# A change to a kernel

A Trainium2 kernel in raw Bass. Each change is traced through the code before it is run; then its result is given, and at the end why.

## The inputs

From the reference program:

~~~python
D_MODEL = 1024
BATCH = 1
SEQ = 256
DEPTH = 1
SSM_HEADS = 16
SSM_HEAD_DIM = 64
SSM_WIDTH = SSM_HEADS * SSM_HEAD_DIM
SSM_GROUPS = 2
SSM_STATE = 128
CONV_WIDTH = 4
CHUNK = 128
CONV_DIM = SSM_WIDTH + 2 * SSM_GROUPS * SSM_STATE
ATT_HEADS = 16
ATT_HEAD_DIM = 64
ATT_WIDTH = ATT_HEADS * ATT_HEAD_DIM
Q_BLOCK = 128
MIX_WIDTH = SSM_WIDTH + ATT_WIDTH
D_FF = 4 * D_MODEL
SPLITS = [SSM_WIDTH,
          SSM_WIDTH + CONV_DIM,
          SSM_WIDTH + CONV_DIM + SSM_HEADS,
          SSM_WIDTH + CONV_DIM + SSM_HEADS + ATT_WIDTH,
          SSM_WIDTH + CONV_DIM + SSM_HEADS + 2 * ATT_WIDTH,
          SSM_WIDTH + CONV_DIM + SSM_HEADS + 3 * ATT_WIDTH]
IN_COLS = SPLITS[-1] + ATT_HEADS
DEEPNORM_ALPHA = (2.0 * DEPTH) ** 0.25
DEEPNORM_BETA = (8.0 * DEPTH) ** -0.25
LN_EPS = 1e-5
RMS_EPS = 1e-5
DEPTH_2 = 2
N_MIXERS = 4
N_MEM = 256
EPS = 1e-6
NEG = -1e30
D_FF_2 = ((8 * D_MODEL // 3 + 255) // 256) * 256
POOL_WINDOWS = (2, 4, 8, 16)
NSA_HEADS = 16
def setup_inputs(seed=0):
    out = dict(first_inputs(seed))
    for name, value in second_inputs(seed + 1).items():
        if name != "x":
            out[name + "_2"] = value
    return out
def setup_inputs(seed=0):
    import zlib
    import numpy as np
    out = dict(_drawn_inputs(seed))
    spreads = {}
    factors = {'b_ada': 3.237,
     'conv_b': 8.0,
     'ssm_norm_w': 3.103,
     'attn_norm_w': 3.121,
     'ln1_b': 5.349,
     'ln2_b': 5.633,
     'ffn1_norm_2': 5.324,
     'mix_norm_2': 3.997,
     'xattn_norm_2': 8.0,
     'mem_norm_2': 8.0,
     'ffn2_norm_2': 6.377,
     'pool_b_2': 3.204,
     'nsa_cmp_pos_2': 2.68,
     'final_norm_2': 2.804}
    for name, (base, spread) in spreads.items():
        noise = np.random.default_rng([zlib.crc32(name.encode()), seed]).standard_normal(out[name].shape)
        drawn = base * np.exp(spread * noise) if base else spread * noise
        out[name] = __import__('jax').numpy.asarray(drawn.astype(out[name].dtype))
    for name, factor in factors.items():
        out[name] = (out[name] * factor).astype(out[name].dtype)
    return out
~~~

## The kernel

This version passes the check below. Parts that the changes do not touch are left out, as marked.

~~~python
from contextlib import ExitStack
import concourse.bass as bass
from concourse import mybir
F32 = mybir.dt.float32
F32R = mybir.dt.float32r
ACT = mybir.ActivationFunctionType
ALU = mybir.AluOpType
AX = mybir.AxisListType
P = 128
S = 256
D = 1024
KC = D // P
# ... lines 13 to 24 left out
AHEAD = 2
# ... lines 26 to 29 left out
_WIDTHS = [("b_ada", 48), ("conv_w", 48), ("conv_b", 12), ("ssm_w", 8), ("attn_w", 8),
# ... lines 31 to 40 left out
STAGES = (_XMEM(0) + [("dtf", 1, 256), ("xbc", 6, SLOT), ("z", 4, SLOT), ("q", 4, SLOT),
                      ("k", 4, SLOT), ("v", 4, SLOT), ("wouta", 4, SLOT), ("woutb", 4, SLOT),
# ... lines 43 to 48 left out
MOD_SLOTS, MOD_FIRST = 24, 8
_FAMILIES = {
# ... lines 51 to 57 left out
    "mix": ([("ssmt", 1), ("foxt", 1), ("xa0t", 1), ("nsat", 1), ("xa1t", 1)],
            {"y": 1, "tr": 4, "tev": 4, "hi": 8, "lo": 8}),
# ... lines 60 to 72 left out
class Stage:
    def __init__(self, name, slots, size, n0, j0):
        self.name, self.slots, self.size, self.n0, self.j0 = name, slots, size, n0, j0
def plan():
    out, n, j = {}, 0, 0
    for name, slots, size in STAGES:
        out[name] = Stage(name, slots, size, n, j)
        n += slots
        if name == "pool":
            j += 4
        else:
            j += slots // 2 if name[:3] == "cmp" or name[0] == "f" and "out" in name else slots
    return out
def build(nc, w, xT_d, memT_d, par_d, rows_d, cond_d, out_d):
    st = plan()
    split_order = [(s, k) for s in st.values() for k in range(s.slots)]
    mem_kv = nc.dram_tensor("mem_kv", (2, P, KC * S), F32).ap()
    ctx = ExitStack()
    with ctx:
# ... lines 92 to 100 left out
        x_hi = sb("x_hi", [P, KC, S], F32R)
        x_lo = sb("x_lo", [P, KC, S], F32R)
# ... lines 103 to 159 left out
        hid_hi = place("hid_hi", [P, 32, S], F32R, 0)
        hid_lo = place("hid_lo", [P, 32, S], F32R, 32)
# ... lines 162 to 174 left out
        Y = place("Y", [P, 2, D], F32, 56)
# ... lines 176 to 179 left out
        qT = place("qT", [P, KC, S], F32, 16)
        kT = place("kT", [P, KC, S], F32, 24)
# ... lines 182 to 191 left out
        Xv = place("Xv", [P, 2, D], F32, 8)
# ... lines 193 to 201 left out
        G = [pb(f"G{b}") for b in range(2)]
# ... lines 203 to 206 left out
        def q(name):
            key = SHARED[name][0] if name in SHARED else name.replace(".", "_")
            if key not in sems:
                sems[key] = sem(key)
            return sems[key]
        def nth(name, count):
            return (SHARED[name][1] if name in SHARED else 0) + count
# ... lines 214 to 217 left out
        s_ev = [sem(f"s_ev{b}") for b in range(2)]
# ... lines 219 to 222 left out
        s_out = sem("s_out")
        def mod_buffer(k):
            if k < MOD_FIRST:
# ... lines 226 to 231 stand in the diff
            return par[:, COL[name] + k:COL[name] + k + 1]
        def bc(ap, shape):
            return ap.broadcast_to(shape)
# ... lines 235 to 241 left out
        def taken(eng, j, i=0, groups=4):
            eng.wait_ge(s_ev[j % 2], j // 2 + 1 + i * (groups // 2))
# ... lines 244 to 246 left out
        def tiles2(bank):
            return bank[:, :].rearrange("p (f c) -> p f c", f=2)
# ... lines 249 to 252 left out
        def _(sp):
# ... lines 254 to 262 left out
            for s in st.values():
                turns = s.slots // RING
                if s.name == "dtf":
                    all_taken(sp, st["xv0"].j0)
                    sp.dma_start(mem_kv[0], kT[:]).then_inc(s_spill, 16)
                if s.name == "xo0":
# ... lines 269 to 271 left out
                    sp.dma_start(Xv[:], mem_kv[1]).then_inc(s_back, 16)
# ... lines 273 to 276 left out
                for slot in range(turns * RING if turns >= 2 else 0, s.slots):
# ... lines 278 to 288 left out
        def _(pe):
# ... lines 290 to 294 left out
            def slot_begins(s, slot, j, i, groups):
                pe.wait_ge(s_lo, s.n0 + slot + 1 + i * RING)
                if j is not None and j >= 2:
                    pe.wait_ge(s_ev[j % 2], j // 2 + i * (groups // 2))
            def gemm_a(s, slot, j, x_h, x_l, kn=KC, nf=2, k0=0, start=True, stop=True, cols=S,
                       ready=None, i=0, groups=4):
                n = s.n0 + slot
                slot_begins(s, slot, j if start else None, i, groups)
                wh = w_hi[n % RING][:, 0:kn * nf * P].rearrange("p (k f c) -> p k f c", k=kn, f=nf)
                wl = w_lo[n % RING][:, 0:kn * nf * P].rearrange("p (k f c) -> p k f c", k=kn, f=nf)
                for f in range(nf):
                    for k in range(kn):
                        if ready and f == 0:
                            pe.wait_ge(q(ready), nth(ready, k + 1))
                        last = mm3(G[j % 2][:, f * S:f * S + cols], wh[:, k, f, :], wl[:, k, f, :],
                                   x_h[:, k0 + k, 0:cols], x_l[:, k0 + k, 0:cols],
                                   start and k == 0, stop and k == kn - 1)
                last.then_inc(s_mm, 1)
            def gemm_b(s, slot, j, x_h, x_l, width=256, ready=None, k0=0):
                n = s.n0 + slot
                slot_begins(s, slot, j, 0, 4)
                wh = w_hi[n % RING][:, 0:KC * width].rearrange("p (k c) -> p k c", k=KC)
                wl = w_lo[n % RING][:, 0:KC * width].rearrange("p (k c) -> p k c", k=KC)
                for t in range(2):
                    for k in range(KC):
                        if ready and t == 0:
                            pe.wait_ge(q(ready), nth(ready, k + 1))
                        tk = slice(t * P, t * P + P)
                        last = mm3(G[j % 2][:, t * width:(t + 1) * width], x_h[:, k0 + k, tk], x_l[:, k0 + k, tk],
                                   wh[:, k, :], wl[:, k, :], k == 0, k == KC - 1)
# ... lines 325 to 331 stand in the diff
                    slot_begins(s, slot, j, 0, 4)
                wh = w_hi[n % RING][:, :].rearrange("p (k c) -> p k c", k=KC)
                wl = w_lo[n % RING][:, :].rearrange("p (k c) -> p k c", k=KC)
                for both in range(part * each, (part + 1) * each):
# ... lines 336 to 339 left out
                    if tokens_first:
                        last = mm3(G[j % 2][:, f * S:(f + 1) * S], x_h[:, k, c], x_l[:, k, c],
                                   wh[:, k, :], wl[:, k, :], k == 0, k == KC - 1)
                    else:
                        last = mm3(G[j % 2][:, f * S:(f + 1) * S], wh[:, k, c], wl[:, k, c],
                                   x_h[:, k, :], x_l[:, k, :], k == 0, k == KC - 1)
                if part == SHARE - 1:
# ... lines 347 to 361 left out
            def transposes(name, src):
                pe.wait_ge(q(name + ".y"), nth(name + ".y", 1))
                for b in range(4):
                    if b >= 2:
                        pe.wait_ge(q(name + ".tev"), nth(name + ".tev", b - 1))
                    for f in range(2):
                        for t in range(2):
                            ft = 2 * b + f
                            last = nc.tensor.transpose(T[b % 2][:, f * S + t * P:f * S + t * P + P],
                                                       src[:, t, ft * P:(ft + 1) * P], ident[:])
                    last.then_inc(q(name + ".tr"), 1)
# ... lines 373 to 412 left out
            for slot in range(4):
                gemm_a(st["xk0"], slot, st["xk0"].j0 + slot, mh, ml, ready="mem0.lo" if slot == 0 else None)
            for slot in range(4):
                gemm_b(st["xv0"], slot, st["xv0"].j0 + slot, mh, ml)
            gemm_b(st["dtf"], 0, st["dtf"].j0, x_hi, x_lo, width=32, ready="h0.lo")
            for slot in range(6):
                gemm_a(st["xbc"], slot, st["xbc"].j0 + slot, x_hi, x_lo)
            def z_slot(slot):
                gemm_b(st["z"], slot, st["z"].j0 + slot, x_hi, x_lo)
# ... lines 422 to 447 left out
            def chunk_states():
# ... lines 449 to 451 left out
                for g in range(2):
                    mm(G[g][:, :], BT[:, g, :], xce[:, g * 512:(g + 1) * 512], start=True, stop=True)\
# ... lines 454 to 458 left out
            for u in range(9):
# ... lines 460 to 474 left out
                        last = mm(O[g][:, (4 * hq + k) * HD:(4 * hq + k + 1) * HD], E[v % 2][:, k, :],
                                  xc[:, c, h * HD:(h + 1) * HD], start=True, stop=True)
                    last.then_inc(q("ssm.ydiag"), 1)
                if u == 2:
# ... lines 479 to 487 stand in the diff
                gemm_b(st["v"], slot, st["v"].j0 + slot, x_hi, x_lo)
            def qk_fox(h, t, bank):
                half = slice((h % 2) * HD, (h % 2 + 1) * HD)
                if t == 0:
                    pe.wait_ge(q("fox.rb"), h + 1)
                    mm(bank[:, 0:P], U[:], RB[h % 2][:, 0:P], start=True, stop=False)
                    return mm(bank[:, 0:P], qT[half, h // 2, 0:P], kT[half, h // 2, 0:P], start=False, stop=True)
                mm(bank[:, 0:S], U[:], RB[h % 2][:, P:3 * P], start=True, stop=False)
                mm(bank[:, 0:P], ones[:], RB[h % 2][:, 0:P], start=False, stop=False)
                return mm(bank[:, 0:S], qT[half, h // 2, P:S], kT[half, h // 2, :], start=False, stop=True)
# ... lines 498 to 503 stand in the diff
                gemm_a(s, slot, s.j0 + slot, hid_hi, hid_lo, k0=8, ready="foxt.lo" if slot == 0 else None)
            mean("wout", L[0])
            mean8("wout", L[1], "wout.sq8")
            def ffn_in(s, ready, after_first=None):
                gemm_a(s, 0, s.j0, x_hi, x_lo, ready=ready)
                if after_first:
                    after_first()
                for slot in range(1, 4):
                    gemm_a(s, slot, s.j0 + slot, x_hi, x_lo)
                turns = s.slots // RING - 1
                with pe.Fori(0, turns) as i:
                    for slot in range(4, 8):
                        gemm_a(s, slot, s.j0 + slot, x_hi, x_lo, i=i)
                for slot in range(4 + 4 * turns, s.slots):
                    gemm_a(s, slot, s.j0 + slot, x_hi, x_lo)
            def ffn_out(s, hidden, chunks, per_slot):
                kn = chunks // 2
                def tile_of(g, i=0, first=False):
                    for part in range(2):
                        if first:
                            pe.wait_ge(q(hidden), nth(hidden, (part + 1) * kn // per_slot))
                        gemm_a(s, 2 * g + part, s.j0 + g, hid_hi, hid_lo, kn=kn, nf=1, k0=part * kn,
                               start=part == 0, stop=part == 1, i=i, groups=2)
# ... lines 527 to 538 left out
            def xattn(l, before):
                name = f"xa{l}"
                j = {x: st[f"x{x}{l}"].j0 for x in "qo"}
                for slot in range(4):
                    gemm_a(st[f"xq{l}"], slot, j["q"] + slot, x_hi, x_lo,
# ... lines 544 to 549 left out
                def qk(h, t, bank):
                    for c in range(2):
                        last = mm(bank[:, 0:S], qT[:, 2 * h + c, t * P:(t + 1) * P], Xk[:, 2 * h + c, :],
                                  start=c == 0, stop=c == 1)
                    return last
                attention(name, XH, 256, lambda t: S, qk, lambda h, c: Xv[:, c, h * 256:(h + 1) * 256])
                transposes(name + "t", AO)
                for slot in range(4):
                    gemm_a(st[f"xo{l}"], slot, j["o"] + slot, hid_hi, hid_lo,
# ... lines 559 to 563 left out
            for g in range(4):
                j = s.j0 + g
                pe.wait_ge(s_ev[j % 2], j // 2)
# ... lines 567 to 569 left out
                for f in range(2):
                    for k in range(2):
                        last = mm3(G[j % 2][:, f * S:(f + 1) * S], wh[:, g, k, f, :], wl[:, g, k, f, :],
                                   x_hi[:, 2 * g + k, :], x_lo[:, 2 * g + k, :], k == 0, k == 1)
# ... lines 574 to 577 left out
            for slot in range(4):
                gemm_a(st["nq"], slot, st["nq"].j0 + slot, x_hi, x_lo,
# ... lines 580 to 582 left out
            for name in ("nkc", "nvc", "nks", "nkw"):
                gemm_a(st[name], 0, st[name].j0, x_hi, x_lo)
            for name, width in (("nvs", 256), ("nvw", 256), ("ng", 48)):
                gemm_b(st[name], 0, st[name].j0, x_hi, x_lo, width=width)
            for b, name in enumerate(("cmpk", "cmpv")):
                pe.wait_ge(q("nsa.bk"), b + 1)
                for slot in range(2):
# ... lines 590 to 594 left out
                    for k in range(KC):
                        last = mm3(G[s.j0 % 2][0:GB, 0:256], bk_hi[b][:, KC * slot + k, :], bk_lo[b][:, KC * slot + k, :],
# ... lines 597 to 615 left out
            for t in range(2):
                for h in range(H):
                    half = slice((h % 2) * HD, (h % 2 + 1) * HD)
                    mm((L, G)[t][h % 2][:, h // 2 * NCMP:(h // 2 + 1) * NCMP], qT[half, h // 2, t * P:(t + 1) * P],
# ... lines 620 to 627 left out
            for t in range(2):
                pe.wait_ge(q("nc.pt"), t + 1)
                for half in range(2):
                    mm((O, G)[t][half][:, :], PT[t][0:HB, half, :], VB[0:HB, :], start=True, stop=True)\
                        .then_inc(q("nc.pv"), 1)
            def qk_nsa(keys_of):
                def f(h, t, bank):
                    half = slice((h % 2) * HD, (h % 2 + 1) * HD)
                    k = keys_of(half, h // 4, t)
                    return mm(bank[:, 0:k.shape[-1]], qT[half, h // 2, t * P:(t + 1) * P], k, start=True, stop=True)
                return f
            pe.wait_ge(q("nc.o"), 4)
            attention("ns", H, HD, lambda t: P * (t + 1), qk_nsa(lambda hf, g, t: ksd[hf, g, 0:P * (t + 1)]),
                      lambda h, c: vs[:, c, (h // 4) * HD:(h // 4 + 1) * HD],
                      lambda step: share(st["xk1"], step, x_hi, x_lo, ready="mem1.lo"))
            pe.wait_ge(q("ns.o"), nth("ns.o", 4))
# ... lines 644 to 649 stand in the diff
                       ready="nsat.lo" if slot == 0 else None)
            xattn(1, "no")
            ffn(1, 2, "xo1")
            mean("f2out1", L[0])
        @block.scalar
        def _(act):
# ... lines 656 to 658 left out
            def split(s, slot, i=0):
                n = s.n0 + slot
                act.wait_ge(s_load[n % RING], 16 * (n // RING + 1) + 16 * i)
                act_(w_hi[n % RING][:, 0:s.size], raw[n % RING][:, 0:s.size], ACT.Copy).then_inc(s_hi, 1)
            def splits_to(k):
                while at[0] <= min(k, len(split_order) - 1):
                    split(*split_order[at[0]])
                    at[0] += 1
            def result(s, slot, i=0):
                act.wait_ge(s_mm, s.n0 + slot + 1 + i * RING)
# ... lines 669 to 671 left out
            def copies(s, outs, func=ACT.Copy, scale=1.0):
                for slot in range(s.slots):
                    splits_to(s.n0 + slot + AHEAD)
                    result(s, slot)
                    act_(outs(slot), tiles2(G[(s.j0 + slot) % 2]), func, scale=scale).then_inc(s_ev[(s.j0 + slot) % 2], 1)
            def row_squares(name, src, junk):
# ... lines 678 to 681 left out
                act_(rtoks[:], rtok[:], ACT.Sqrt, bias=eps1[:], scale=1.0 / D).then_inc(q(name + ".root"), 1)
            def features_hi(name, chunk0, gain=None):
                for b in range(4):
                    act.wait_ge(q(name + ".tr"), nth(name + ".tr", b + 1))
                    for f in range(2):
                        ft = 2 * b + f
                        act_(hid_hi[:, chunk0 + ft, :], T[b % 2][:, f * S:(f + 1) * S], ACT.Copy,
# ... lines 689 to 695 stand in the diff
                    if part == 0:
                        act.wait_ge(s_load[n % RING], 16 * (n // RING + 1))
                    last = act_(w_hi[n % RING][:, c], raw[n % RING][:, c], ACT.Copy)
# ... lines 699 to 709 stand in the diff
                    act.wait_ge(q(name + ".l"), nth(name + ".l", u + 1))
                    if u >= 2:
                        act.wait_ge(q(name + ".tp"), nth(name + ".tp", u - 1))
                    nk, col = keys(t), base + t * heads + h
                    act_(Pr[u % 2][:, 0:nk], Lm[u % 2][:, 0:nk], ACT.Exp, bias=nmax[:, col:col + 1], scale=-1.0,
# ... lines 715 to 717 left out
            def hi_and_squares(name, ft, gain, squares=True):
                if gain:
                    act_(x_hi[:, ft, :], X[:, ft, :], ACT.Copy, scale=pc(*gain(ft))).then_inc(q(name + ".hi"), 1)
                if squares:
                    act_(T8[:, ft, :], X[:, ft, :], ACT.Square).then_inc(q(name + ".sq"), 1)
            def residual(name, s, gain, nf, per):
                for g in range(KC // nf):
                    if s.name != "pool":
                        splits_to(s.n0 + g * per + per - 1 + AHEAD)
# ... lines 727 to 729 left out
            def ffn_in(s, before, width, chunks):
                def slot_(slot, i=0):
                    j = s.j0 + slot
                    if chunks == 2:
                        result(s, slot, i)
                        act_(sg[slot % 2][:, :], G[j % 2][:, :], ACT.Relu).then_inc(s_ev[j % 2], 1)
# ... lines 736 to 740 left out
                    act_(hid_hi[:, bass.ds(c0, chunks), :], hb[slot % 2][:, 0:width].rearrange("p (k c) -> p k c", k=chunks),
                         ACT.Copy).then_inc(q(s.name + ".hi"), 1)
                for slot in range(4):
                    splits_to(s.n0 + slot + AHEAD)
# ... lines 745 to 747 left out
                turns = (s.slots - AHEAD) // RING - 1
                with act.Fori(0, turns) as i:
                    for slot in range(4, 8):
                        split(s, slot + AHEAD, i)
                        slot_(slot, i)
                at[0] += turns * RING
                for slot in range(4 + 4 * turns, s.slots):
                    splits_to(s.n0 + slot + AHEAD)
# ... lines 756 to 763 left out
            for ft in range(KC):
                act.wait_ge(q("mem0.t"), ft + 1)
                act_(mh[:, ft, :], T8[:, ft, :], ACT.Copy).then_inc(q("mem0.hi"), 1)
            copies(st["xk0"], lambda k: kT[:, 2 * k:2 * k + 2, :])
            for ft in range(KC):
                act.wait_ge(q("h0.t"), ft + 1)
                act_(x_hi[:, ft, :], T8[:, ft, :], ACT.Copy).then_inc(q("h0.hi"), 1)
            copies(st["xv0"], lambda k: V0[:, :, k * 256:(k + 1) * 256])
# ... lines 772 to 775 left out
            def exps():
                act.wait_ge(q("ssm.v"), 1)
                own(act_(tok["mag"][:], tok["v"][:], ACT.Abs))
                act_(tok["e"][:], tok["mag"][:], ACT.Exp, scale=-1.0).then_inc(q("ssm.exp"), 1)
# ... lines 780 to 786 stand in the diff
                act_(Zs[:, :, slot * 256:(slot + 1) * 256], tiles2(G[(z.j0 + slot) % 2]), ACT.Silu)\
                    .then_inc(s_ev[(z.j0 + slot) % 2], 1)
            splits_to(st["dtf"].n0 + AHEAD)
            act.wait_ge(q("ssm.pad"), 1)
            for slot in range(s.slots):
                splits_to(s.n0 + slot + AHEAD)
                result(s, slot)
                f0 = 2 * xbc_slot(slot)
                act_(CX[:, f0:f0 + 2, 3:3 + S], tiles2(G[(s.j0 + slot) % 2]), ACT.Copy)\
                    .then_inc(s_ev[(s.j0 + slot) % 2], 1)
# ... lines 797 to 805 left out
            act_(BT[:], L[0][:, 0:S].rearrange("p (g c) -> p g c", g=2), ACT.Copy).then_inc(q("ssm.bts"), 1)
            z_silu(0)
            for b in range(4):
# ... lines 809 to 812 left out
                act_(XsT[:, t, fh * 512:(fh + 1) * 512], T[b % 2][:, :], ACT.Copy).then_inc(q("ssm.xt"), 1)
# ... lines 814 to 820 left out
            for u in range(8):
                act.wait_ge(q("ssm.seg"), u + 1)
                if u >= 2:
                    act.wait_ge(q("ssm.ydiag"), u - 1)
                act_(E[u % 2][:], T[u % 2][:, :].rearrange("p (k c) -> p k c", k=4), ACT.Exp).then_inc(q("ssm.e"), 1)
                if u == 3:
# ... lines 827 to 840 stand in the diff
                if name != "wout":
                    act_(X[:], X[:], ACT.Copy, scale=ALPHA).then_inc(q(name + ".ax"), 1)
                for g in range(KC // nf):
                    splits_to(s.n0 + g * per + per - 1 + AHEAD)
# ... lines 845 to 848 left out
                for ft in range(KC + 1):
                    if ft < KC:
                        act.wait_ge(q(name + ".xn"), ft + 1)
                        act_(X[:, ft, :], X[:, ft, :], ACT.Identity, bias=pc(lnb, ft), scale=pc(lng, ft))\
# ... lines 853 to 855 left out
            def after1(ft):
                act.wait_ge(q("ln1.t"), ft + 1)
                act_(x_hi[:, ft, :], T8[:, ft, :], ACT.Copy).then_inc(q("ln1.hi"), 1)
# ... lines 859 to 864 left out
            def xattn(l, before):
                name = f"xa{l}"
                for slot in range(4):
                    splits_to(st[f"xq{l}"].n0 + slot + AHEAD)
# ... lines 869 to 871 left out
                features_hi(name + "t", 0)
# ... lines 873 to 876 left out
            splits_to(st["pool"].n0 + AHEAD)
            for g in range(4):
                act.wait_ge(q("pmix.p"), g + 1)
                src = (wa, wb)[g % 2]
                act_(x_hi[:, 2 * g:2 * g + 2, :], src[:, 2 * g:2 * g + 2, :], ACT.Copy).then_inc(q("pmix.hi"), 1)
# ... lines 882 to 887 left out
            splits_to(st["nq"].n0 + AHEAD)
            root("f1out1", L[0][:, 0:S], eps2)
            root("f1out1", T[0][:, 0:2], eps2, count=2, out=RTs[:])
            for slot in range(1, 4):
                splits_to(st["nq"].n0 + slot + AHEAD)
            for b, name in enumerate(("nkc", "nvc")):
                splits_to(st[name].n0 + AHEAD)
                act.wait_ge(q("nsa.blk"), b + 1)
                act_(bk_hi[b][:], bk[:].rearrange("p j g n -> p j (g n)"), ACT.Copy).then_inc(q("nsa.bkh"), 1)
            splits_to(st["nks"].n0 + AHEAD)
            splits_to(st["nkw"].n0 + AHEAD)
            for name, out in (("nvs", vs), ("nvw", vw)):
                s = st[name]
                splits_to(s.n0 + AHEAD)
                result(s, 0)
                if name == "nvs":
                    act.wait_ge(q("nsa.rt"), 1)
                for t in range(2):
                    last = act_(out[:, t, :], G[s.j0 % 2][:, t * 256:(t + 1) * 256], ACT.Copy, scale=RT[:, t:t + 1])
                last.then_inc(s_ev[s.j0 % 2], 1)
            s = st["ng"]
            splits_to(s.n0 + AHEAD)
            result(s, 0)
            for t in range(2):
                last = act_(gates[:, t, :], G[s.j0 % 2][:, t * 48:(t + 1) * 48], ACT.Sigmoid, scale=RT[:, t:t + 1])
            last.then_inc(s_ev[s.j0 % 2], 1)
            for b, name in enumerate(("cmpk", "cmpv")):
                s = st[name]
                for slot in range(2):
                    splits_to(s.n0 + slot + AHEAD)
                result(s, 1)
                act_(GH[b][0:GB, :], G[s.j0 % 2][0:GB, 0:256], ACT.Gelu_apprx_tanh).then_inc(s_ev[s.j0 % 2], 1)
            act.wait_ge(q("nsa.ht"), 1)
            act_(HG[:], T[0][:, 0:2 * GB].rearrange("p (k n) -> p k n", k=2), ACT.Copy).then_inc(q("nsa.hx"), 1)
            act.wait_ge(q("nsa.ht"), 2)
            for k in range(2):
                last = act_(HX[:, k, :].rearrange("p (g h n) -> p g h n", g=G_KV, h=2),
                            bc(T[1][:, k * GB:(k + 1) * GB].rearrange("p (g n) -> p g n", g=G_KV).unsqueeze(2),
                               [P, G_KV, 2, NCMP]), ACT.Copy)
            last.then_inc(q("nsa.hx"), 1)
            act.wait_ge(q("nsa.kc"), 1)
            act_(KC_T[:], T[0][:, 0:60].rearrange("p (g n) -> p g n", g=G_KV), ACT.Copy).then_inc(q("nsa.ready"), 1)
# ... lines 930 to 932 left out
            for t in range(2):
                for half in range(2):
                    act.wait_ge(q("nc.pv"), 2 * t + half + 1)
                    act_(AO[:, t, :].rearrange("p (h two d) -> p two h d", two=2, d=HD)[:, half], h8((O, G)[t][half][:, :]),
                         ACT.Copy).then_inc(q("nc.o"), 1)
            attention("ns", H, lambda t: P * (t + 1), 32,
# ... lines 939 to 944 stand in the diff
            ffn_in(st["f2in1"], "xo1", 256, 1)
            residual("f2out1", st["f2out1"], None, 1, 2)
            root("f2out1", L[0][:, 0:S], eps2)
        @block.vector
        def _(dve):
# ... lines 950 to 952 left out
            def modulation_half(k, f):
# ... lines 954 to 956 left out
                part = w_[:, f * D:(f + 1) * D]
                last = v.tensor_tensor_reduce(out=part, in0=part, in1=cond[:], scale=1.0, scalar=0.0, op0=ALU.mult,
# ... lines 959 to 965 left out
            def gated_update(s, g, nf, per, gate0):
                j = s.j0 + g
                result(s, g * per + per - 1)
                for ft in range(g * nf, g * nf + nf):
                    f = ft - g * nf
                    last = v.scalar_tensor_tensor(X[:, ft, :], G[j % 2][:, f * S:(f + 1) * S],
                                                  mod1[:, gate0 + ft:gate0 + ft + 1], X[:, ft, :], ALU.mult, ALU.add)
                last.then_inc(s_ev[j % 2], 1)
# ... lines 974 to 985 left out
            def splits_to(k):
                while at[0] <= min(k, len(split_order) - 1):
                    split(*split_order[at[0]])
                    at[0] += 1
            def result(s, slot, i=0):
                dve.wait_ge(s_mm, s.n0 + slot + 1 + i * RING)
            def splits_over(s):
                for slot in range(s.slots):
                    splits_to(s.n0 + slot + AHEAD)
# ... lines 995 to 1003 left out
            def features_lo(name, chunk0, gain=None):
                for b in range(4):
                    dve.wait_ge(q(name + ".hi"), nth(name + ".hi", 2 * b + 2))
                    for f in range(2):
                        ft = 2 * b + f
                        v.scalar_tensor_tensor(hid_lo[:, chunk0 + ft, :], T[b % 2][:, f * S:(f + 1) * S],
                                               pc(gain, ft) if gain else 1.0, hid_hi[:, chunk0 + ft, :].bitcast(F32),
                                               ALU.mult, ALU.subtract).then_inc(q(name + ".lo"), 1)
                    dve.wait_ge(q(name + ".lo"), nth(name + ".lo", 2 * b + 2))
# ... lines 1013 to 1019 stand in the diff
                    if part == 4:
                        dve.wait_ge(s_hi, n + 1)
                    last = v.tensor_tensor(w_lo[n % RING][:, c], raw[n % RING][:, c], w_hi[n % RING][:, c].bitcast(F32),
                                           ALU.subtract)
                    if part == 7:
                        last.then_inc(s_lo, 1)
                        at[0] += 1
            def attention(name, heads, hd, keys, masks, base, take, beside_=lambda step: None):
                units = [(h, t) for h in range(heads) for t in range(2)]
                per = 512 // hd
                for step in range(len(units) + 2):
                    if step < len(units):
# ... lines 1032 to 1036 left out
                        v.tensor_tensor_reduce(out=Lm[step % 2][:, 0:nk], in0=L[step % 2][:, 0:nk], in1=masks(t),
                                               scale=-1.0, scalar=3e38, op0=ALU.add, op1=ALU.min,
# ... lines 1039 to 1068 left out
            def residual(name, s, nf, per, factor, gain):
                def lo(ft):
                    dve.wait_ge(q(name + ".hi"), nth(name + ".hi", ft + 1))
                    v.scalar_tensor_tensor(x_lo[:, ft, :], X[:, ft, :], pc(*gain(ft)), x_hi[:, ft, :].bitcast(F32),
                                           ALU.mult, ALU.subtract).then_inc(q(name + ".lo"), 1)
                for g in range(KC // nf):
                    j = s.j0 + g
                    if s.name == "pool":
                        if g < 3:
                            dve.wait_ge(q("pmix.mm"), g + 1)
                        else:
                            result(s, 0)
                    else:
                        splits_to(s.n0 + g * per + per - 1 + AHEAD)
                        result(s, g * per + per - 1)
                    for f in range(nf):
                        ft = g * nf + f
                        last = v.scalar_tensor_tensor(X[:, ft, :], G[j % 2][:, f * S:(f + 1) * S],
                                                      factor if isinstance(factor, float) else factor(ft),
                                                      X[:, ft, :], ALU.mult, ALU.add)
                    last.then_inc(s_ev[j % 2], 1)
# ... lines 1090 to 1095 left out
            def ffn_in(s, before, width, chunks):
                def lo(slot, i=0):
                    dve.wait_ge(q(s.name + ".hi"), nth(s.name + ".hi", slot + 1 + i * RING))
                    c0 = chunks * slot + i * (chunks * RING)
                    v.tensor_tensor(hid_lo[:, bass.ds(c0, chunks), :],
                                    hb[slot % 2][:, 0:width].rearrange("p (k c) -> p k c", k=chunks),
                                    hid_hi[:, bass.ds(c0, chunks), :].bitcast(F32), ALU.subtract)\
                        .then_inc(q(s.name + ".lo"), 1)
                def slot_(slot, split_ahead, i=0):
                    j = s.j0 + slot
                    if chunks == 1:
                        result(s, slot, i)
                        v.tensor_tensor(gu[slot % 2][:], tiles2(G[j % 2]), bc(R[:].unsqueeze(1), [P, 2, S]), ALU.mult)\
                            .then_inc(s_ev[j % 2], 1)
# ... lines 1110 to 1123 left out
                for slot in range(4):
                    if slot == 0 and before:
                        inverse(before)
                    slot_(slot, lambda: splits_to(s.n0 + slot + AHEAD))
                turns = (s.slots - AHEAD) // RING - 1
                with dve.Fori(0, turns) as i:
                    for slot in range(4, 8):
                        slot_(slot, lambda: split(s, slot + AHEAD, i), i)
                at[0] += turns * RING
                for slot in range(4 + 4 * turns, s.slots):
                    slot_(slot, lambda: splits_to(s.n0 + slot + AHEAD))
                lo(s.slots - 1)
# ... lines 1136 to 1150 left out
            splits_to(1)
# ... lines 1152 to 1154 left out
            for slot in range(4):
                modulations_to(2 * slot + 2)
                splits_to(slot + AHEAD)
            biased(0, 16)
            dve.wait_ge(s_in, 16)
            for ft in range(KC + 1):
# ... lines 1161 to 1163 left out
                if ft:
                    dve.wait_ge(q("h0.hi"), ft)
                    v.tensor_tensor(x_lo[:, ft - 1, :], T8[:, ft - 1, :], x_hi[:, ft - 1, :].bitcast(F32),
# ... lines 1167 to 1169 left out
            splits_to(s.n0 + AHEAD)
            result(s, 0)
            t32 = lambda c0: bc(rows[:, c0:c0 + 32].unsqueeze(1), [P, 2, 32])
            v.tensor_tensor(tok["v"][:], G[s.j0 % 2][:, 0:64].rearrange("p (t c) -> p t c", t=2), t32(0), ALU.add)\
                .then_inc(s_ev[s.j0 % 2], 1)
# ... lines 1175 to 1193 left out
            for slot in range(s.slots):
                splits_to(s.n0 + slot + AHEAD)
# ... lines 1196 to 1206 left out
                    steps_and_gates()
            heads8 = lambda ap: bc(ap.unsqueeze(2), [P, 8, HD])
            dve.wait_ge(q("ssm.cb"), 1)
            v.tensor_tensor(CB[:], O[0][:, :].rearrange("p (k c) -> p k c", k=4), bc(U[:].unsqueeze(1), [P, 4, P]),
# ... lines 1211 to 1217 stand in the diff
            dve.wait_ge(q("ssm.ex"), 2)
            v.tensor_tensor(xce[:].rearrange("p (h d) -> p h d", h=H), xc[:, 0, :].rearrange("p (h d) -> p h d", h=H),
                            bc(dend[:].unsqueeze(2), [P, H, HD]), ALU.mult).then_inc(q("ssm.xce"), 1)
            dve.wait_ge(q("ssm.cbm"), 1)
            for u in range(9):
# ... lines 1223 to 1226 left out
                if u and u % 2 == 0:
# ... lines 1228 to 1232 left out
                    v.tensor_tensor(Y[:, c, cols], O[g][:, :], Y[:, c, cols], ALU.add).then_inc(q("ssm.yo"), 1)
                    if c == 1:
                        dve.wait_ge(q("ssm.off"), g + 1)
                        tmp = T8[:, 0:2, :].rearrange("p a b -> p (a b)")
                        own(v.tensor_tensor(h8(tmp), h8(L[g][:, :]), heads8(dout[:, 8 * g:8 * g + 8]), ALU.mult))
                        dve.wait_ge(q("ssm.yo"), u // 2)
# ... lines 1239 to 1257 stand in the diff
                beside(st["wouta"], step)
            attention("fox", H, HD, lambda t: P * (t + 1), causal, 0, plain_take("fox", 8), beside_fox)
# ... lines 1260 to 1265 stand in the diff
                if name != "wout":
                    dve.wait_ge(q(name + ".ax"), 1)
                for g in range(KC // nf):
                    splits_to(s.n0 + g * per + per - 1 + AHEAD)
                    gated_update(s, g, nf, per, gate0)
# ... lines 1271 to 1279 left out
            for step in range(KC + 2):
# ... lines 1281 to 1287 left out
                if step >= 2:
                    dve.wait_ge(q("ln1.hi"), nth("ln1.hi", step - 1))
                    v.tensor_tensor(x_lo[:, step - 2, :], T8[:, step - 2, :], x_hi[:, step - 2, :].bitcast(F32),
# ... lines 1291 to 1294 left out
            for step in range(KC + 1):
                if step < KC:
                    normalised("ffout", step)
                if step:
                    ft = step - 1
                    dve.wait_ge(q("ln2.hi"), nth("ln2.hi", ft + 1))
                    v.scalar_tensor_tensor(x_lo[:, ft, :], X[:, ft, :], pc("ffn1", ft), x_hi[:, ft, :].bitcast(F32),
                                           ALU.mult, ALU.subtract).then_inc(q("ln2.lo"), 1)
            def scaled_queries(s, scale, before):
                for slot in range(4):
                    j = s.j0 + slot
                    splits_to(s.n0 + slot + AHEAD)
                    if slot == 0:
                        inverse(before)
                    result(s, slot)
                    v.scalar_tensor_tensor(qT[:, 2 * slot:2 * slot + 2, :], tiles2(G[j % 2]), scale,
                                           bc(R[:].unsqueeze(1), [P, 2, S]), ALU.mult, ALU.mult).then_inc(s_ev[j % 2], 1)
            def xattn(l, before):
# ... lines 1313 to 1317 left out
                features_lo(name + "t", 0)
# ... lines 1319 to 1322 left out
            splits_to(st["pool"].n0 + AHEAD)
# ... lines 1324 to 1333 left out
            for g, dst in enumerate((wa, wb, wa, wb)):
# ... lines 1335 to 1340 left out
                v.tensor_tensor(x_lo[:, c, :], dst[:, c, :], x_hi[:, c, :].bitcast(F32), ALU.subtract)\
# ... lines 1342 to 1356 left out
            def both_halves(s, dst, shift):
                result(s, 0)
                src = tiles2(G[s.j0 % 2])
# ... lines 1360 to 1365 left out
                last.then_inc(s_ev[s.j0 % 2], 1)
            for b, name in enumerate(("nkc", "nvc")):
                s = st[name]
                splits_to(s.n0 + AHEAD)
# ... lines 1370 to 1381 left out
            for name, dst in (("nks", ksd), ("nkw", kwd)):
                splits_to(st[name].n0 + AHEAD)
# ... lines 1384 to 1401 left out
            for t in range(2):
                dve.wait_ge(q("nc.qk"), H * (t + 1))
                for odd in range(2):
                    own(v.tensor_tensor(heads(LC[:, t, :])[:, 8 * odd:8 * odd + 8],
                                        (L, G)[t][odd][:, 0:HB].rearrange("p (h n) -> p h n", h=8),
# ... lines 1407 to 1422 left out
                v.tensor_copy(PT[t][0:HB, :, :], T[t][0:HB, 0:2 * P].rearrange("p (c n) -> p c n", c=2)).then_inc(q("nc.pt"), 1)
            dve.wait_ge(q("nc.o"), 4)
            attention("ns", H, HD, lambda t: P * (t + 1), causal, 32, gated_take("ns", 1),
                      lambda step: beside(st["xk1"], step))
# ... lines 1427 to 1432 stand in the diff
            ffn_in(st["f2in1"], "xo1", 256, 1)
            residual("f2out1", st["f2out1"], 1, 2, 0.5, None)
            inverse("f2out1")
            for ft in range(KC):
# ... lines 1437 to 1439 left out
        def _(pool):
# ... lines 1441 to 1445 left out
            def load_modulation(k):
                w_, load = mod_buffer(k)
                if MOD_FIRST > k >= 4:
                    pool.wait_ge(q("ada"), k - 3)
                if k >= MOD_FIRST + 3:
# ... lines 1451 to 1470 left out
            for k in range(MOD_FIRST):
                pool.wait_ge(s_load[min(k, 2) + 1], 16)
                load_modulation(k)
            pool.wait_ge(q("ada"), MOD_FIRST)
# ... lines 1475 to 1477 left out
            for u in range(8):
# ... lines 1479 to 1484 left out
                if u == 1:
                    pool.wait_ge(q("ssm.xt"), 4)
                    for t in range(2):
                        last = g_.tensor_tensor(Y[:, t, :].rearrange("p (h d) -> p h d", h=H),
                                                XsT[:, t, :].rearrange("p (h d) -> p h d", h=H),
                                                bc(rows[:, 48:64].unsqueeze(2), [P, H, HD]), ALU.mult)
                    last.then_inc(q("ssm.dx"), 1)
            pool.wait_ge(q("ssmt.y"), nth("ssmt.y", 1))
            pool.wait_ge(q("ssmt.tr"), 4)
            for k in range(MOD_FIRST, 20):
                load_modulation(k)
            for h in range(H):
                if h >= 2 and h % 2 == 0 and 20 + h // 2 - 1 < MOD_SLOTS:
                    load_modulation(20 + h // 2 - 1)
                if h >= 2:
                    pool.wait_ge(q("fox.qk"), nth("fox.qk", 2 * h - 2))
                g_.tensor_scalar(RB[h % 2][:, 0:P], SG[:, P:2 * P], lf[:, 0, h:h + 1], None, ALU.mult)
# ... lines 1502 to 1529 left out
            mem(1, x_hi, x_lo)
# ... lines 1531 to 1558 left out
def lay_out(x):
# ... lines 1560 to 1568 left out
    out["wouta"], out["woutb"] = _slots(g("w_out")[0][:D], 256), _slots(g("w_out")[0][D:], 256)
# ... lines 1570 to 1592 left out
    parts = {"b_ada": _cols(g("b_ada")),
             "conv_w": np.concatenate([_cols(conv[k]) for k in range(4)], 1), "conv_b": _cols(g("conv_b")),
             "ssm_w": _cols(g("ssm_norm_w")), "attn_w": _cols(g("attn_norm_w")),
# ... lines 1596 to 1624 left out
~~~

## The check

Each version is built for the chip and then run in the instruction-level simulator with its race detector on. The run must end, and the outputs must be finite and agree with the reference within bounds. A version can fail by a data race, a semaphore race, a deadlock, NaN or inf, wrong values, a read of memory that it has not written, or a refusal by the build. The simulator fills memory that was never written with NaN and refuses most reads of bytes that still belong to an earlier tile. The race detector takes semaphore waits and drains, with what follows from them, as order. Queue order serves between TensorE's matmuls and transposes, except in the row-tile case below; on another engine it does not order a compute instruction's write after an earlier compute instruction's read, whatever the distance. It also counts as data races, when nothing orders them, two engines on one PSUM bank and 32-partition quadrant, reads included; two matmuls from different row tiles of one tiling mode into one bank and quadrant; and two Pool instructions in which different Q7 cores both read or both write the same 16 partitions, the cores being counted from each operand's start partition. A wait on an engine's compute instruction covers its earlier compute instructions. Most reads of SBUF or PSUM bytes last written under another tensor's name are refused, padding included.

## Change 1, to the kernel above

~~~diff
--- before.py
+++ after.py
@@ -226,6 +226,8 @@
                 return mod_w[k % 4], (k % 4, 16 * (k // 4 + 1))
             k -= MOD_FIRST
             return mod_w2[k % 3], (4 + k % 3, 16 * (k // 3 + 1))
+        def beside_slots(s):
+            return 3 if s.name in ("wouta", "xv1") else s.slots
         def xbc_slot(slot):
             return (slot + 4) % 6
         def pc(name, k=0):
@@ -325,7 +327,7 @@
                 last.then_inc(s_mm, 1)
             def share(s, at_, x_h, x_l, tokens_first=False, ready=None):
                 slot, part = divmod(at_, SHARE)
-                if slot >= s.slots:
+                if slot >= beside_slots(s):
                     return
                 n, j, each = s.n0 + slot, s.j0 + slot, 2 * KC // SHARE
                 if part == 0:
@@ -479,9 +481,10 @@
                     chunk_states()
                 if u == 4:
                     from_states()
-            transposes("ssmt", Y)
             for slot in range(4):
                 gemm_a(st["q"], slot, st["q"].j0 + slot, x_hi, x_lo)
+                if slot == 1:
+                    transposes("ssmt", Y)
             for slot in range(4):
                 gemm_a(st["k"], slot, st["k"].j0 + slot, x_hi, x_lo)
             for slot in range(4):
@@ -498,6 +501,7 @@
             all_taken(pe, st["wouta"].j0)
             attention("fox", H, HD, lambda t: P * (t + 1), qk_fox, lambda h, c: V[:, c, h * HD:(h + 1) * HD],
                       lambda step: share(st["wouta"], step, hid_hi, hid_lo, ready="ssmt.lo"))
+            gemm_a(st["wouta"], 3, st["wouta"].j0 + 3, hid_hi, hid_lo)
             transposes("foxt", AO)
             s = st["woutb"]
             for slot in range(4):
@@ -644,6 +648,7 @@
             attention("nw", H, HD, lambda t: P * (t + 1), qk_nsa(lambda hf, g, t: kwd[hf, g, 0:P * (t + 1)]),
                       lambda h, c: vw[:, c, (h // 4) * HD:(h // 4 + 1) * HD],
                       lambda step: share(st["xv1"], step, x_hi, x_lo, tokens_first=True))
+            gemm_b(st["xv1"], 3, st["xv1"].j0 + 3, x_hi, x_lo)
             transposes("nsat", AO)
             for slot in range(4):
                 gemm_a(st["no"], slot, st["no"].j0 + slot, hid_hi, hid_lo,
@@ -689,7 +694,7 @@
                              scale=pc(gain, ft) if gain else 1.0).then_inc(q(name + ".hi"), 1)
             def beside(s, u, out):
                 slot, part = divmod(u, SHARE)
-                if slot < s.slots and part < 4:
+                if slot < beside_slots(s) and part < 4:
                     t, k = split_order[s.n0 + slot + AHEAD]
                     n, each = t.n0 + k, t.size // 4
                     c = slice(part * each, (part + 1) * each)
@@ -699,11 +704,10 @@
                     if part == 3:
                         last.then_inc(s_hi, 1)
                         at[0] += 1
-                if part == 0:
-                    if slot and out:
-                        j = s.j0 + slot - 1
-                        result(s, slot - 1)
-                        act_(out(slot - 1), tiles2(G[j % 2]), ACT.Copy).then_inc(s_ev[j % 2], 1)
+                if part == 0 and 1 <= slot <= beside_slots(s) and out:
+                    j = s.j0 + slot - 1
+                    result(s, slot - 1)
+                    act_(out(slot - 1), tiles2(G[j % 2]), ACT.Copy).then_inc(s_ev[j % 2], 1)
             def attention(name, heads, keys, base, beside_=lambda u: None):
                 for u in range(2 * heads):
                     h, t = divmod(u, 2)
@@ -780,7 +784,7 @@
                 act_(negA[:], rows[:, 32:48], ACT.Exp).then_inc(q("ssm.exp"), 1)
             def z_silu(slot):
                 z = st["z"]
-                splits_to(min(z.n0 + slot + AHEAD, st["q"].n0 - 1))
+                splits_to(z.n0 + slot + AHEAD)
                 result(z, slot)
                 if slot == 0:
                     act.wait_ge(s_spill, 32)
@@ -827,14 +831,20 @@
                     for g in range(2):
                         act.wait_ge(q("ssm.state"), g + 1)
                         act_(STt[:, g, :], G[g][:, :], ACT.Copy).then_inc(q("ssm.st"), 1)
-            splits_to(st["q"].n0 + 1)
             row_squares("ssmt", Y, xce[:])
-            features_hi("ssmt", 0, "ssm_w")
-            for name, out in (("q", qT), ("k", kT)):
-                copies(st[name], lambda k: out[:, 2 * k:2 * k + 2, :], scale=0.125 if name == "q" else 1.0)
+            s = st["q"]
+            for slot in range(4):
+                splits_to(s.n0 + slot + AHEAD)
+                result(s, slot)
+                act_(qT[:, 2 * slot:2 * slot + 2, :], tiles2(G[(s.j0 + slot) % 2]), ACT.Copy, scale=0.125)\
+                    .then_inc(s_ev[(s.j0 + slot) % 2], 1)
+                if slot == 1:
+                    features_hi("ssmt", 0, "ssm_w")
+            copies(st["k"], lambda k: kT[:, 2 * k:2 * k + 2, :])
             copies(st["v"], lambda k: V[:, :, k * 256:(k + 1) * 256])
             act_(X[:], X[:], ACT.Copy, scale=ALPHA).then_inc(q("wout.ax"), 1)
             attention("fox", H, lambda t: P * (t + 1), 0, lambda u: beside(st["wouta"], u, None))
+            splits_to(st["wouta"].n0 + 3 + AHEAD)
             row_squares("foxt", AO, T8[:, 0:4, :].rearrange("p a b -> p (a b)"))
             features_hi("foxt", 8, "attn_w")
             def layer_norm(name, s, lng, lnb, after, nf, per):
@@ -939,6 +949,9 @@
                       lambda u: beside(st["xk1"], u, lambda k: Xk[:, 2 * k:2 * k + 2, :]))
             attention("nw", H, lambda t: P * (t + 1), 64,
                       lambda u: beside(st["xv1"], u, lambda k: Xv[:, :, k * 256:(k + 1) * 256]))
+            splits_to(st["xv1"].n0 + 3 + AHEAD)
+            result(st["xv1"], 3)
+            act_(Xv[:, :, 768:], tiles2(G[(st["xv1"].j0 + 3) % 2]), ACT.Copy).then_inc(s_ev[(st["xv1"].j0 + 3) % 2], 1)
             features_hi("nsat", 0)
             residual("no", st["no"], lambda ft: ("xattn", 8 + ft), 2, 1)
             xattn(1, "no")
@@ -1013,7 +1026,7 @@
                     dve.nop().then_inc(q(name + ".tev"), 1)
             def beside(s, step):
                 slot, part = divmod(step, SHARE)
-                if slot < s.slots and part >= 4:
+                if slot < beside_slots(s) and part >= 4:
                     t, k = split_order[s.n0 + slot + AHEAD]
                     n, each = t.n0 + k, t.size // 4
                     c = slice((part - 4) * each, (part - 3) * each)
@@ -1211,7 +1224,7 @@
                             ALU.mult).then_inc(q("ssm.cbm"), 1)
             for b in range(4):
                 t, fh = divmod(b, 2)
-                splits_to(min(st["z"].n0 + b + AHEAD - 1, st["q"].n0 - 1))
+                splits_to(st["z"].n0 + b + AHEAD)
                 dve.wait_ge(q("ssm.xt"), b + 1)
                 own(v.tensor_tensor(h8(xc[:, t, fh * 512:(fh + 1) * 512]), h8(XsT[:, t, fh * 512:(fh + 1) * 512]),
                                     heads8(dt_t[:, t, 8 * fh:8 * fh + 8]), ALU.mult))
@@ -1239,19 +1252,19 @@
                         own(v.tensor_tensor(Y[:, c, cols], Y[:, c, cols], tmp, ALU.add))
             dve.wait_ge(q("ssm.yo"), 4)
             v.tensor_tensor(Y[:], Y[:], Zs[:], ALU.mult).then_inc(q("ssmt.in"), 1)
-            splits_to(st["q"].n0 + 1)
             row_scale("ssmt", Y)
-            features_lo("ssmt", 0, "ssm_w")
             for name in "qkv":
                 for slot in range(4):
                     splits_to(st[name].n0 + slot + AHEAD)
                     modulations_to(mods[0] + 1)
+                    if name == "q" and slot == 1:
+                        features_lo("ssmt", 0, "ssm_w")
             causal = lambda t: mask[:, P:2 * P] if t == 0 else mask[:, :]
             biased(16, 24)
             dve.wait_ge(q("wout.ax"), 1)
             def beside_fox(step):
                 slot, part = divmod(step, SHARE)
-                if part == 0 and slot in range(1, 5):
+                if part == 0 and 1 <= slot <= beside_slots(st["wouta"]):
                     gated_update(st["wouta"], slot - 1, 2, 1, 16)
                 if part in (1, 3) and slot < 4:
                     modulation_half(20 + slot, part // 2)
@@ -1260,6 +1273,8 @@
             mods[0] = MOD_SLOTS
             dve.wait_ge(q("fox.o"), nth("fox.o", 4))
             dve.nop().then_inc(q("foxt.in"), 1)
+            splits_to(st["wouta"].n0 + 3 + AHEAD)
+            gated_update(st["wouta"], 3, 2, 1, 16)
             row_scale("foxt", AO)
             features_lo("foxt", 8, "attn_w")
             def layer_norm(name, s, gate0, nf, per):
@@ -1427,6 +1442,7 @@
             attention("nw", H, HD, lambda t: P * (t + 1), causal, 64, gated_take("nw", 2),
                       lambda step: beside(st["xv1"], step))
             dve.nop().then_inc(q("nsat.y"), 1)
+            splits_to(st["xv1"].n0 + 3 + AHEAD)
             features_lo("nsat", 0)
             residual("no", st["no"], 2, 1, 1.0, lambda ft: ("xattn", 8 + ft))
             xattn(1, "no")
~~~

### Trace

1. Hunks in order.
- `beside_slots`: 3 for `wouta` and `xv1`, else `s.slots`.
- PE `share`: stops at `beside_slots`.
- PE: `transposes("ssmt", Y)` moves behind q slot 1 (T banks, `ssmt.y/tr/tev`, G, `s_lo`, `s_ev`).
- PE: `gemm_a` for wouta slot 3 after "fox"; `gemm_b` for xv1 slot 3 after "nw".
- ACT `beside`: splits and G copies limited by `beside_slots`.
- ACT `z_silu`: the clamp at `q.n0 - 1` goes (`w_hi` ring, `s_hi`).
- ACT: `splits_to(q.n0 + 1)` removed, q copies unrolled, `features_hi("ssmt")` after slot 1 (qT, `hid_hi`).
- ACT: `splits_to` after "fox" and "nw", copy into `Xv[:, :, 768:]`.
- DVE `beside`: limit.
- DVE xc loop: split target becomes `z.n0 + b + AHEAD`, clamp removed (`w_lo`, `s_lo`, `s_hi`).
- DVE: `features_lo("ssmt")` moves into the q loop.
- DVE `beside_fox` limit; `splits_to` and `gated_update(…, 3, …)` after "fox"; `splits_to` after "nw".

2. Constants. `s_load[n % RING]`, four-slot stages and `range(4, 8)` loops fit RING = 4. With Z = `z.n0`, `q.n0` = Z+4. The old `beside_fox` used `slot in range(1, 5)` with part 0, and the DVE attention runs 32 + 2 steps, so step 32 is slot 4 with SHARE = 8. Parts 0..7 in DVE `beside` agree with that.

3. DVE split target in the xc loop: does it close a cycle? The old targets were Z+1, Z+2, Z+3, Z+3; the new ones are Z+2, Z+3, Z+4, Z+5. The body of DVE `split` is left out; the printed `beside` twin waits `dve.wait_ge(s_hi, n + 1)` before reading `w_hi`, so split n needs ACT's split n.
- b=0: DVE needs ACT split Z+2. ACT makes it in `z_silu(0)` by `splits_to(z.n0 + 0 + AHEAD)`, before its XsT loop.
- b=1: DVE needs ACT split Z+3. ACT's xbc loop reached xbc.n0+5+2 = Z+1, `z_silu(0)` reached Z+2, so Z+3 comes with `z_silu(1)`.
- b=2 needs `z_silu(2)`, b=3 needs `z_silu(3)`.
The calls of `z_silu(1..3)` stand in left-out lines (809 to 820), as do PE's `z_slot` calls. In `z_silu(k)` the split comes before `result(z, k)`, so split Z+k+2 depends on PE only through z slots up to k-1 and whatever precedes the call on ACT. PE z slot k needs `s_lo` ≥ Z+k+1: slots 0 to 2 are served by b=0, slot 3 at b=1. A cycle would need an ACT instruction ahead of `z_silu(b)` that depends on DVE's split for that b or on DVE work behind it, such as xc product b. The printed XsT copies and the `ssm.xt` increments come from PE transposes, and the E loop that depends on xc lies after line 820. The printed lines show no cycle; the placement of the calls stays unseen.

4. Ring reuse by the earlier splits. Split Z+4 overwrites ring slot of Z, read by PE in z slot 0. ACT does it in `z_silu(2)`, after `result(z, 1)` of the previous call waited `s_mm` ≥ Z+2. Split Z+5 in `z_silu(3)` overwrites Z+1's slot, under the same wait. DVE's `w_lo` write waits `s_hi`, which follows from that ACT wait. The load of `raw` for Z+4 needs DVE split Z done, which happened in the xbc loop. Both overwrites are ordered.

5. G banks for q slots 0 and 1, now ahead of the transposes. `chunk_states` writes `G[g]` whole, and ACT reads them by `act_(STt[:, g, :], G[g][:, :], ACT.Copy).then_inc(q("ssm.st"), 1)` without `s_ev`. Formerly the wait on `ssmt.y` stood between. Now q slot 0 waits only `s_lo` and `s_ev` for z slot 2. Is the STt copy ordered before PE's rewrite? `from_states()` at u == 4 precedes the q loop on PE, and DVE waits `ssm.off` for its results in `L[g]`. Its body is left out. Separately, PE's ydiag loop reads `E[v % 2]` up to v = 7, produced by ACT's Exp at u = 7, which comes after the copies at u == 3 on ACT; a wait on that instruction covers ACT's earlier ones. A wait that covers that Exp, directly or through another engine, is in lines 460 to 474, and PE cannot read E correctly without it, so the order is carried by data the passing loop consumes.

6. qT written earlier than `features_hi`. `qT` is placed at 16, `kT` at 24, `Y` at 56, each 8 KiB per partition. Whether XsT, Zs, xc, xce or CX share 16..24 is left out. ACT writes qT chunks 0 to 3 after `row_squares("ssmt", Y, xce[:])`, which reads the Y finished by `v.tensor_tensor(Y[:], Y[:], Zs[:], ALU.mult).then_inc(q("ssmt.in"), 1)`. That product follows `dve.wait_ge(q("ssm.yo"), 4)`, hence all ydiag matmuls, Pool's read of XsT into Y, and DVE's last read of xc; the product itself is the read of Zs. Every SSM reader is complete before the first qT write. Y itself is still read by the transposes, but 56..64 is clear of 16..24. The junk write to `xce` by ACT is a write, and its semaphore chain is in lines left out.

7. `hid_hi[:, 0:8]` covers 0..8 and `hid_lo[:, 0:8]` covers 32..40, at 1 KiB per chunk. Neither meets qT, so the new order of qT and hid writes touches no common byte.

8. The q, transpose cycle run by hand, Q = Z+4. PE: slot 0 and slot 1 need `s_lo` ≥ Q+1, Q+2, supplied at b=2 and b=3. Then `ssmt.y`. ACT: `row_squares`, split Q+2, copy 0, split Q+3, copy 1, `features_hi`. DVE: `row_scale` gives `ssmt.y`, split Q+2, split Q+3, `features_lo`. DVE's split Q+3 needs ACT's, which needs `result(q, 0)`, available. `features_lo` raises `ssmt.tev` for b ≥ 2 of the transposes. PE slot 2 needs `s_lo` ≥ Q+3 and copy 0. ACT split Q+4 follows `features_hi` and `result(q, 1)`, freeing ring slot Q. No edge points backwards. Pool's waits on `ssmt.y` and `ssmt.tr` ≥ 4 are still met.

9. wouta, W = `wouta.n0`. `at[0]` stands at W+2 after v. `beside` splits W+2, W+3, W+4 for slots 0..2; the added `splits_to(W+5)` makes the fourth. ACT's overwrite of ring slot W+1 comes after Exp u = 31, whose PE inputs follow share slot 1 (steps 8 to 15), so it is covered. PE slot 3 needs `s_lo` ≥ W+4, given at step 15, and `s_ev` from `gated_update(1)` at step 16. DVE updates 0, 1, 2 at steps 8, 16, 24, skips step 32, and updates 3 after `result`. ACT's split precedes `row_squares("foxt")`, so DVE's split W+5 is served before `row_scale`. `ssmt.lo` was waited at slot 0. Counts of `s_mm`, `s_ev`, `s_hi`, `s_lo` are unchanged at 4 each.

10. xv1. In "ns", xk1 keeps 4 slots; ACT's u runs 0..31, so slots 1..3 copy results 0..2, the same as the old `if slot and out` except at u = 0. In "nw", u = 8, 16, 24 copy xv1 results 0..2. The added lines copy result 3 into `Xv[:, :, 768:]`, shape [P, 2, 256], matching `tiles2`. `gemm_b` writes `G[:, t*256:(t+1)*256]` tokens first, as `share` did. Where xk1's result 3 is copied is not visible in the printed lines; the diff leaves that path as it was. If the old code reached slot 4 of xv1 through an extra call at line 715 or after, the new condition `slot <= 3` skips it and the explicit copy replaces it, one `s_ev` increment either way; for xk1 `slot <= 4` keeps it. PE's read of Xv in `xattn(1)` follows `nsat.lo`, downstream of `features_hi("nsat")`, which is after the copy on ACT.

11. Weighing. No printed line shows a race, a miscount or an illegal operand; the ACT read of G and T are different banks. The riskiest new access is PE's write of `G` for q slot 0 without the `ssmt.y` wait, closed by the E chain of step 5. The largest unseen risk is the cycle of step 3, where DVE now needs `z_silu(3)`'s split before its last xc product; a deadlock ranks first among possible faults. The forecast is a pass.

Verdict before the run: it passes the check (chance of passing: 66 in 100).

### Result

The version deadlocked.

~~~text
DeadlockException: Deadlock detected!
simulate(): machine quiescent with 44 timeline(s) still parked — deadlock:
  core 0 I-10603: parked on SemWait { wait: SyncWait { sync_type: semaphore, id: 141, ant_name: Some("mix_tr"), wait_mode: sem_ge_imm, wait_value: Some(3), wait_reg: None }, receive_overhead_ns: 8 }
  core 0 I-110: parked on SemWait { wait: SyncWait { sync_type: semaphore, id: 106, ant_name: Some("s_mm"), wait_mode: sem_ge_imm, wait_value: Some(22), wait_reg: None }, receive_overhead_ns: 0 }
  core 0 I-12638: parked on SemWait { wait: SyncWait { sync_type: semaphore, id: 225, ant_name: Some("ada_load4"), wait_mode: sem_ge_imm, wait_value: Some(16), wait_reg: None }, receive_overhead_ns: 7 }
[cut]
~~~

## Trying a fix

The wait `mix_tr` >= 3 fits ACT's `features_hi("ssmt")` at b = 2. PE's third transpose group needs `ssmt.tev`, raised in DVE's `features_lo("ssmt")`. The change put that call after `modulations_to(mods[0] + 1)` of q slots 0 and 1. The first takes modulation 8, for which `mod_buffer` gives load index 4 and count 16: `ada_load4` >= 16. Pool issues that load only after `pool.wait_ge(q("ssmt.tr"), 4)`, so DVE, Pool and PE wait in a ring. `s_mm` >= 22 is q slot 2 (19 + 2 + 1), behind the transposes; the waiter is unnamed and the list is cut. Modulations must start after `features_lo`, still twelve of them. Pool's wait likely protects its buffers, so the DVE order is mended.

~~~diff
--- before.py
+++ after.py
@@ -1257,7 +1257,9 @@
                 for slot in range(4):
                     splits_to(st[name].n0 + slot + AHEAD)
-                    modulations_to(mods[0] + 1)
                     if name == "q" and slot == 1:
                         features_lo("ssmt", 0, "ssm_w")
+                        modulations_to(mods[0] + 1)
+                    if name != "q" or slot:
+                        modulations_to(mods[0] + 1)
             causal = lambda t: mask[:, P:2 * P] if t == 0 else mask[:, :]
             biased(16, 24)
~~~

DVE now reaches `features_lo` with only splits Q+2 and Q+3 before it, both served by ACT before its `features_hi`. Then `ssmt.tev` lets PE finish four groups, and Pool loads modulation 8. Slot 0 makes none and slot 1 makes two, so the count still goes from 8 to 20 before `biased(16, 24)`. The remaining risk is a race in the moved qT copies, or a fault in the `wouta` or `xv1` tails, which this deadlock may have hidden. Chance of passing: 80 in 100.

The patched version passed the check.

The pass confirms the cause for the simulator (not run on a chip). The patch cures the cycle: DVE raises `ssmt.tev` before its first modulation whose load Pool issues behind its wait on `ssmt.tr`. All of the change stays; q slot 0 only gives up its modulation to slot 1. "Modulations must start after `features_lo`" holds only for modulations 8 to 23, and only while Pool keeps its `ssmt.tr` wait ahead of their loads. What that wait protects is a guess at left-out lines. The body of `modulations_to` is left out too; that it waits on the load is read from `ada_load4` in the list of parked waits.

## Why change 1 failed

A wait can be met only if the increment it needs does not itself stand behind that wait, through queue order and other waits. An engine takes the waits in its queue in program order. In the passing kernel `features_lo("ssmt", 0, "ssm_w")` stood ahead of the whole q loop, which kept this rule. A chip would hang too: the Trainium skill, "Debugging Trainium Hangs", names unsatisfiable semaphore waits as a cause.

The trace in hindsight. Step 8 went wrong. It listed DVE's queue as "`row_scale` gives `ssmt.y`, split Q+2, split Q+3, `features_lo`", dropping `modulations_to(mods[0] + 1)`, which is printed in the same hunk and reached twice before `features_lo`.

It then closed with "Pool's waits on `ssmt.y` and `ssmt.tr` ≥ 4 are still met", without asking who needs the loads printed directly under those waits. For `ssmt.tr` that sentence is false: ACT is parked on a count of 3, so Pool never sees 4. So "No edge points backwards" was false.

The fault that step 11 ranked first, the `z_silu` split cycle of step 3, did not occur: the patched version keeps those lines and passes.

Step 10's "except at u = 0" is also false, since the old `if slot and out` skipped slot 0 as well. The split and `s_lo` counts of steps 8 and 9 recount correctly.

To carry over. When a block that raises a semaphore moves later on its engine's queue, list every call it now stands behind, unchanged context lines included. Follow each of their waits to the producing engine and check whether that producer waits on the moved block, directly or through other engines, as Pool did here through PE.
